# A change to a kernel

A Trainium2 kernel in Tile. Each change is traced through the code before it is run; then its result is given, and at the end why.

## The inputs

From the reference program:

~~~python
D_MODEL = 1024
BATCH = 1
SEQ = 256
DEPTH = 2
N_A_LAYERS = DEPTH // 2
N_B_LAYERS = DEPTH - N_A_LAYERS
N_META = 16
EPS = 1e-6
NEG_INF = -1e30
D_FF = 2816
GLA_HEADS = 4
GLA_DK = D_MODEL // 2 // GLA_HEADS
GLA_DV = D_MODEL // GLA_HEADS
GLA_QK = GLA_HEADS * GLA_DK
GLA_V = GLA_HEADS * GLA_DV
GLA_RANK = 16
GLA_TAU = 16.0
GLA_IN = 2 * GLA_QK + 2 * GLA_V + GLA_RANK
CHUNK = 64
N_Q_HEADS = 16
N_KV_HEADS = 4
HEAD_DIM = 64
GROUP = N_Q_HEADS // N_KV_HEADS
WINDOW = 128
ROT_DIM = HEAD_DIM // 4
ROPE_THETA = 500000.0
DEPTH_2 = 1
HG_HEADS = 4
HG_DK = 128
HG_DV = 128
HG_KEY_WIDTH = HG_HEADS * HG_DK
HG_WIDTH = HG_HEADS * HG_DV
HG_CHUNK = 64
MB_HEADS = 8
MB_DH = 64
MB_WIDTH = MB_HEADS * MB_DH
MB_BLOCK = 256
MB_TOPK = 3
MB_QCHUNK = 16
REL_BUCKETS = 32
REL_MAX_DIST = 128
N_GROUPS = 4
EXPERTS_PER_GROUP = 8
N_EXPERTS = N_GROUPS * EXPERTS_PER_GROUP
TOP_K = 2
EXPERT_HIDDEN = 512
MOE_BLOCK = 128
DN_ALPHA = (2.0 * DEPTH_2) ** 0.25
DN_BETA = (8.0 * DEPTH_2) ** -0.25
def setup_inputs(seed=0):
    out = dict(first_inputs(seed))
    for name, value in second_inputs(seed + 1).items():
        if name != "x":
            out[name + "_2"] = value
    return out
def setup_inputs(seed=0):
    import zlib
    import numpy as np
    out = dict(_drawn_inputs(seed))
    spreads = {}
    factors = {'gla_norm': 2.706,
     'kv_norm': 3.182,
     'swa_sinks': 8.0,
     'b_in_2': 8.0,
     'lb_logits_2': 7.995,
     'hg_norm_g_2': 3.565,
     'rel_bias_2': 3.22,
     'b_group_2': 38.335,
     'b_expert_2': 24.197,
     'ln2_b_2': 2.809}
    for name, (base, spread) in spreads.items():
        noise = np.random.default_rng([zlib.crc32(name.encode()), seed]).standard_normal(out[name].shape)
        drawn = base * np.exp(spread * noise) if base else spread * noise
        out[name] = __import__('jax').numpy.asarray(drawn.astype(out[name].dtype))
    for name, factor in factors.items():
        out[name] = (out[name] * factor).astype(out[name].dtype)
    return out
~~~

## The kernel

This version passes the check below. Parts that the changes do not touch are left out, as marked.

~~~python
import math
from contextlib import ExitStack, contextmanager
import numpy as np
import concourse.bass as bass
import concourse.tile as tile
from concourse import mybir
F32 = mybir.dt.float32
F32R = mybir.dt.float32r
AF = mybir.ActivationFunctionType
ALU = mybir.AluOpType
AX = mybir.AxisListType.X
PSUM = bass.MemoryType.PSUM
P = 128
D = 1024
KT = D // P
NM = 16
S = 256
L = NM + S
# ... lines 19 to 21 left out
CH = 2048
HALF = 1024
NEG = -1e30
NE = 32
# ... lines 26 to 40 stand in the diff
        self.raw, self.n, self.parts = raw, n, {}
    def __call__(self, c, n):
# ... lines 43 to 48 stand in the diff
        self.V, self.TT = nc.vector, nc.vector.tensor_tensor
# ... lines 50 to 60 stand in the diff
        with ExitStack() as st:
            pool = lambda **k: st.enter_context(self.tc.tile_pool(**k))
            self.xp = pool(name="xp", bufs=1)
            self.h = self.xp.tile([P, KT, L], F32, name="h")
# ... lines 65 to 72 stand in the diff
            ap = self.A[k]
            shape = list(ap.shape)
            if k.startswith("mask_b"):
                n = shape[1] * shape[2]
                raw = self.raw.tile([P, CH], F32, tag="raw", name="raw_mask")[:, :n]
                self.nc.gpsimd.dma_start(raw, ap)
                t = pool.tile(shape, mybir.dt.uint8, name="c_" + k)
                self.V.tensor_copy(t, raw.rearrange("p (l t) -> p l t", t=P))
            else:
                t = pool.tile(shape, F32, name="c_" + k)
                self.nc.gpsimd.dma_start(t, ap)
            self.c[k] = t
    def mm(self, name="mm"):
        return self.pmm.tile([P, 512], F32, tag="mm", name=name)
    def ax(self, name="ax"):
        return self.pax.tile([P, 512], F32, tag="ax", name=name)
# ... lines 89 to 95 stand in the diff
    def split(self, hi, lo, src):
        self.nc.scalar.copy(hi, src)
        self.TT(lo, src, hi.bitcast(F32), op=ALU.subtract)
    def load(self, ap, n=CH, start=True):
        ring = self.rings[self.turn % len(self.rings)]
        self.turn += 1
        raw = ring.tile([P, CH], F32, tag="raw", name="raw")
        if start:
            self.nc.sync.dma_start(raw[:, :n], ap)
        return Weights(raw, n)
    def split_weights(self, w, native=()):
        for i, c in enumerate(range(0, w.n, HALF)):
# ... lines 108 to 110 left out
            ring = self.pairs[self.half % len(self.pairs)]
            self.half += 1
            hi = ring.tile([P, HALF], F32R, tag="whi", name="whi")
            lo = ring.tile([P, HALF], F32R, tag="wlo", name="wlo")
# ... lines 115 to 117 left out
    def weights(self, ap, n, native=()):
        return self.split_weights(self.load(ap, n), native)
    def mm3(self, ps, w, x, start, stop):
        self.mmul(ps, w[0], x[0], start=start, stop=False)
        self.mmul(ps, w[0], x[1], start=False, stop=False)
        self.mmul(ps, w[1], x[0], start=False, stop=stop)
    def rstd(self, parts, T, n, eps_tile, tag="rstd"):
        ps = self.ax("ps_sum")[:, :T]
# ... lines 126 to 128 left out
        self.act(s, ps, AF.Ln, bias=eps_tile, scale=1.0 / n)
        self.act(r0, s, AF.Exp, scale=-0.5)
# ... lines 131 to 133 left out
        self.TT(a, r0, r0, op=ALU.mult)
        self.TT(a, a, w, op=ALU.mult)
        r = self.work(T, tag)
        self.stt(r, a, 1.5, r0, op0=ALU.add, op1=ALU.mult)
# ... lines 138 to 149 left out
        ps = {}
# ... lines 151 to 172 left out
        pss = [self.mm("pt0"), self.mm("pt1")]
# ... lines 174 to 187 left out
        src = self.h[:, k, L - T :]
        hi, lo = self.xh[:, k, :T], self.xl[:, k, :T]
# ... lines 190 to 193 left out
        self.act(hi, src, AF.Copy, scale=g)
        self.stt(lo, src, g, hi.bitcast(F32), op0=ALU.mult, op1=ALU.subtract)
    def sum_sq(self, T):
        acc = self.work(T, "acc")
# ... lines 198 to 205 left out
    def out_proj(self, W, nk, x, T, j, half, nxt, nT, lead=False):
        y = self.y
        acc = self.work(T, "acc")
        last = []
# ... lines 210 to 233 left out
        gains = self.half_gains if half else self.gains
# ... lines 235 to 240 left out
    def ffn(self, T, layer, which, nxt, nT, r=None, between=None):
        nc, A = self.nc, self.A
# ... lines 243 to 245 left out
        R = [r]
        def first():
            R[0] = self.rstd_h(T) if r is None else r
        with self.tc.tile_pool(name="ffn", bufs=1) as fp:
# ... lines 250 to 276 left out
        pv = self.ax("pv")
# ... lines 278 to 285 left out
    def gla(self):
        nc, A, T = self.nc, self.A, L
        x = (self.xh, self.xl)
        ot = self.y
        R = []
        with self.tc.tile_pool(name="gla", bufs=1) as gp:
# ... lines 292 to 322 left out
        wlr = self.raw.tile([P, CH], F32, tag="raw", name="wlr")[:, : KT * NM]
# ... lines 324 to 327 left out
        ps = self.mm()[:NM, :T]
# ... lines 329 to 348 left out
        T, TT, stt, mmul, V = L, self.TT, self.stt, self.mmul, self.V
# ... lines 350 to 365 left out
        for n, (src, c) in enumerate(((bA, 1), (bB, 2), (bB, 3))):
            ex(qd[:, L + n * P : L + n * P + P], src, c, 1.0)
        ex(kd[:, :NM], b[:, :NM], 0, -1.0)
        for n, (src, c) in enumerate(((bA, 1), (bA, 2), (bB, 3))):
# ... lines 370 to 373 left out
        mult = dict(op0=ALU.mult, op1=ALU.mult)
# ... lines 375 to 382 left out
        pm = self.ax("pm")[:NM, :T]
# ... lines 384 to 389 left out
        at, am = w(3 * P, "gat"), w(T, "gam")[:NM]
# ... lines 391 to 414 left out
        ps = self.ax("ps_rope")[:, :T]
        self.mmul(ps, self.c["rot"], src, start=True, stop=True)
        a = self.t(T)
        self.TT(a, ps, sin, op=ALU.mult)
        b = self.t(T)
        self.TT(b, src, cos, op=ALU.mult)
        for rows, dst in dsts:
            self.TT(dst, a[rows], b[rows], op=ALU.add)
    def shared_kv(self):
# ... lines 424 to 428 left out
        R = []
# ... lines 430 to 439 left out
        first = lambda: R.append(self.rstd_h(T))
        self.linear(get, KT, 4, (self.xh, self.xl), T, evac, lead=True, first=first)
        return R[0]
    def swa(self):
        nc, A, T = self.nc, self.A, S
        x = (self.xh, self.xl)
        R = []
        with self.tc.tile_pool(name="swa", bufs=1) as sp:
# ... lines 448 to 475 left out
        neg, den, es, mx = (st[:, i] for i in range(4))
# ... lines 477 to 515 left out
        self.TT(den, den, es, op=ALU.add)
# ... lines 517 to 552 left out
        with self.tc.tile_pool(name="blk1", bufs=1) as self.blk:
# ... lines 554 to 571 left out
        lv = self.raw.tile([P, CH], F32, tag="raw", name="lv")[:, : 9 * P]
# ... lines 573 to 581 left out
        hot = self.raw.tile([P, CH], F32, tag="raw", name="hot")[:33, :384]
        nc.gpsimd.dma_start(hot, self.A["buckets"])
        ps = self.ax("ps_rb")[:8, :384]
        nc.tensor.matmul(ps, rb, hot, start=True, stop=True)
        val = self.raw.tile([P, CH], F32, tag="raw", name="val")[:8, :384]
# ... lines 587 to 590 left out
        src = bass.AP(scr.tensor, scr.offset, [[1, P], [384, 8], [1, 256]])
# ... lines 592 to 602 left out
    def lower_bound(self):
        V, TT, C = self.V, self.TT, self.c
        new = lambda n, name: self.blk.tile([P] + n, F32, name=name)
# ... lines 606 to 616 left out
    def mixers(self, right):
        nc, A, T = self.nc, self.A, S
        V, TT, stt, act, mmul = self.V, self.TT, self.stt, self.act, self.mmul
        C = self.c
# ... lines 621 to 625 left out
        with self.tc.tile_pool(name="mix", bufs=1) as mp:
            def t_(n, name, dt=F32, tag=None):
                return mp.tile([P] + n, dt, tag=tag or name, name=name)
# ... lines 629 to 652 left out
                        nc.tensor.transpose(pt[:, ns], f[:, ns], C["ident"])
# ... lines 654 to 692 left out
            raw2 = self.tc.tile_pool(name="raw2", bufs=RAW2, side="right")
# ... lines 694 to 723 left out
            def product(w, n, kk):
                ts = slice(n * P, n * P + P)
                for j in range(2):
                    wh, wl = w(kk % 2 * D + j * 512, 512)
                    mmul(z[n][j], ch[:, kk, ts], wh, start=kk == 0, stop=False)
                    mmul(z[n][j], cl[:, kk, ts], wh, start=False, stop=False)
                    mmul(z[n][j], ch[:, kk, ts], wl, start=False, stop=kk == KT - 1)
            for c in range(2):
                w = self.weights(A["w_out_2"][c], CH)
                for i in range(4):
                    product(w, i % 2, 2 * c + i // 2)
            for n in range(2):
                for kk in range(KT):
                    zk = z[n][kk // 4][:, kk % 4 * P : kk % 4 * P + P]
                    hk = self.h[:, kk, NM + n * P : NM + n * P + P]
                    mmul(zk, hk, self.scaled, start=False, stop=False)
            ws = [self.weights(A["w_out_2"][c], CH) for c in (2, 3)]
# ... lines 741 to 747 stand in the diff
        LV = C["levels"]
        hs = slice(2 * hp, 2 * hp + 2)
        for lv in range(9):
            if lv % 2 == 0 and lv < 8:
                exps = mp.tile([P, 2, 2, T], F32, tag="hex", name="hex", bufs=3)
                for i in range(2):
                    hc = slice((2 * hp + i) * P, (2 * hp + i) * P + P)
                    pe = self.ax("pe")
                    for n in range(2):
                        parts = ((0, lv + 1, 2),)
                        if lv == 0 and n == 0:
                            parts = ((0, 0, 1), (1, 2, 1))
                        for c, c0, cn in parts:
                            cols = LV[:, c0 * P : (c0 + cn) * P]
                            po = pe[:, (2 * n + c) * P : (2 * n + c + cn) * P]
# ... lines 763 to 816 left out
    def moba(self, mp, q, k, v, oh, ol):
        T = S
        V, mmul = self.V, self.mmul
        cols = (slice(0, P), slice(P, 3 * P))
# ... lines 821 to 848 left out
        po = {}
# ... lines 850 to 856 left out
                self.nc.tensor.transpose(pt[:, sl], s[:, sl], self.c["ident"])
# ... lines 858 to 864 left out
        for hd in range(8):
            nxt = scores(hd + 1) if hd < 7 else None
            values(hd, *s)
            s = nxt
    def layer_stats(self, pool, src):
        bs = pool.tile([P, 2, 6], F32, tag="bs", name="bs", bufs=2)
        for j in range(2):
            self.V.bn_stats(bs[:, j], src[j])
        mv = pool.tile([P, 2], F32, tag="mv", name="mv", bufs=2)
        self.V.bn_aggr(mv, bs)
        sd = pool.tile([P, 1], F32, tag="sd", name="sd", bufs=2)
# ... lines 876 to 918 stand in the diff
            m = t_([1], name + "m")
            V.reduce_max(m, src, axis=AX)
            oh = t_([n], name + "o")
            TT(oh, src, bc(m, n), op=ALU.is_ge)
            i = t_([1], name + "i")
            order = C["descend"][:, :n].rearrange("p (o n) -> p o n", o=1)
            TT(oh, oh, order.broadcast_to([P, 2, n]), op=ALU.mult)
# ... lines 926 to 928 left out
        gm, goh = first_max(gl, 4, "rg")
        pen = t_([4], "pen")
        ts_(pen, goh, -NEG, NEG, op0=ALU.mult, op1=ALU.add)
        sel, sel2 = t_([32], "sel"), t_([32], "sel2")
        for n in range(2):
            e4 = lambda ap: ap[:, n].rearrange("p (g e) -> p g e", g=4)
            p4 = pen[:, n].rearrange("p (g o) -> p g o", o=1).broadcast_to([P, 4, 8])
            TT(e4(sel), e4(el), p4, op=ALU.add)
        m1, o1 = first_max(sel, 32, "r1")
        stt(sel2, o1, 2 * NEG, sel, op0=ALU.mult, op1=ALU.add)
# ... lines 939 to 1085 stand in the diff
                for n in range(2):
                    pz = ps[:, z * 256 : z * 256 + 256]
                    xk = src[:, n, k * P : k * P + P]
                    mmul(pz, xk, G[q][:, n, :, 0], start=n == 0, stop=n == 1)
            return ps
        def gathered(q, k, ps, copy):
            xq[q, k] = tile_([P, 4, 2, CAP], "xq", XQ, F32R)
            copy(xq[q, k], ps.rearrange("p (z e c) -> p e z c", z=2, e=4))
        def gate_up(i, e, k, pss):
            xs = xq[e // 4, k][:, e % 4].rearrange("p z c -> p (z c)")
            product(i, pss, xs, k == 0, k == KT - 1)
        def copy_sums(pss):
            gs = tile_([P, 2, 512], "gs")
            for j in range(2):
                nc.scalar.copy(gs[:, j], pss[j])
            return gs
# ... lines 1102 to 1121 stand in the diff
            ]
            for n in range(2):
                nc.tensor.transpose(ps[:, n * P : n * P + P], ge[n], C["ident"])
            pw = ps[:, 2 * P : 2 * P + 1]
            for n in range(2):
                mmul(pw, ge[n], wgt[:, n, e : e + 1], start=n == 0, stop=n == 1)
            return ps
        def slots_copy(ps):
            sT = tile_([P, 2 * P], "sT", 2, F32R)
            nc.scalar.copy(sT, ps[:, : 2 * P])
            ws = tile_([P, 1], "ws")
            V.tensor_copy(ws, ps[:, 2 * P : 2 * P + 1])
            return sT, ws
        def down(i, k, py, hT):
            product(i, py, hT[:, k].rearrange("p z c -> p (z c)"), k == 0, k == 3)
        def weighted(py, ws):
            y = self.yp.tile([P, 2, 2, 512], F32R, tag="y", name="ye")
            for j in range(2):
                act(y[:, 0, j], py[j], AF.Copy, scale=ws)
                yh = y[:, 0, j].bitcast(F32)
                stt(y[:, 1, j], py[j], ws, yh, op0=ALU.mult, op1=ALU.subtract)
            return y
        def scatter(e, sT, y, n, j):
            st = sT[:, n * P : n * P + P]
# ... lines 1146 to 1192 stand in the diff
                if q + 1 < NE // 4:
                    for gk in GATHER.get((x, k), ()):
                        pend.setdefault("gather", []).append((q + 1, gk, gather(q + 1, gk)))
                if k < KT - 1:
# ... lines 1197 to 1204 stand in the diff
                for k in range(4):
                    down(i, k, py, hT)
                    i += 1
                    if e > 0 and KT + k in SCATTER:
# ... lines 1209 to 1227 stand in the diff
        V, TT = nc.vector, nc.vector.tensor_tensor
        mmul = nc.tensor.matmul
        with ExitStack() as st:
            pool = lambda **k: st.enter_context(self.tc.tile_pool(**k))
# ... lines 1232 to 1238 stand in the diff
            for n in range(2):
                nc.tensor.transpose(ps[:NE, n * P : n * P + P], over[:, n], C["ident"])
            V.tensor_copy(wT, ps[:NE, :S])
            scr = dr.tile([NE, S], F32, name="w_scr")
            nc.sync.dma_start(scr, wT)
            x1 = ov.tile([P, KT, S], F32, name="x1")
            for k in range(KT):
                ps = self.pm("ox")[:, :S]
                for n in range(2):
                    for z, src in enumerate((xth, xtl)):
                        sv = src[:, n, k * P : k * P + P].bitcast(F32)
                        pn = ps[:, n * P : n * P + P]
# ... lines 1251 to 1254 left out
            with self.tc.For_i(0, NE, 1) as e:
                wb = ov.tile([P, S], F32, name="wb")
                row = scr[bass.ds(e, 1), :]
# ... lines 1258 to 1262 left out
                    w = self.raw.tile([P, CH], F32, tag="raw", name="ow")
# ... lines 1264 to 1280 left out
                    w = self.raw.tile([P, CH], F32, tag="raw", name="ow")
# ... lines 1282 to 1293 left out
            for n in range(2):
                for j in range(2):
                    ps = self.pm("ot")
                    for k in range(4):
                        src = ya[:, j * 4 + k, n * P : n * P + P]
                        nc.tensor.transpose(ps[:, k * P : k * P + P], src, C["ident"])
                    t = ov.tile([P, 512], F32, name="ot")
                    V.tensor_copy(t, ps)
                    TT(acc[n][j], acc[n][j], t, op=ALU.add)
# ... lines 1303 to 1309 stand in the diff
            nc.sync.dma_start(self.h[:, k : k + n], self.A["h0"][:, k : k + n])
            for c in range(0 if half is None else 2):
                sl = slice(half * HALF, half * HALF + HALF)
                nc.sync.dma_start(self.early[c].raw[:, sl], w_in[0, c, :, sl])
        start(0, 2, 0)
# ... lines 1315 to 1321 stand in the diff
        self.eps6 = new([P, 1], "eps6")
        nc.vector.memset(self.eps6, EPS)
        self.eps5 = new([P, 1], "eps5")
# ... lines 1325 to 1332 stand in the diff
        w.reshape(K // P, P, M // cols, cols).transpose(2, 1, 0, 3)
    ).reshape(M // cols, P, K // P * cols)
def layouts(i):
    o = {}
    a = {k: np.asarray(v) for k, v in i.items()}
    h0 = np.concatenate([a["meta_tokens"], a["x"][0]], axis=0)
    o["h0"] = np.ascontiguousarray(h0.T.reshape(KT, P, L).transpose(1, 0, 2))
    gains = np.concatenate([a["norm_gains"].reshape(12, D), a["kv_norm"][None]])
# ... lines 1341 to 1369 left out
    cols = lambda x: [x[..., 0:1024], x[..., 1536:3072], x[..., 3584:]]
# ... lines 1371 to 1388 left out
    ln = np.concatenate([a["ln1_g_2"], a["ln1_b_2"]])
    o["ln1"] = np.ascontiguousarray(np.broadcast_to(ln, (P, 2, D)))
    wr = np.concatenate([a["w_group_2"][0], a["w_expert_2"][0]], axis=1)
    o["w_router"] = np.ascontiguousarray(wr.reshape(KT, P, 36).transpose(1, 0, 2))
    br = np.concatenate([a["b_group_2"][0], a["b_expert_2"][0]])
    o["b_router"] = np.ascontiguousarray(np.broadcast_to(br, (P, 36)))
    for name, src, n in (("w_gu", "w_gate_up_2", 4), ("w_dn", "w_down_2", 2)):
# ... lines 1396 to 1402 stand in the diff
    cos, sin = np.ones((2, 64, L), f), np.zeros((2, 64, L), f)
    cos[:, :8] = cos[:, 8:16] = np.cos(ang)
    sin[:, :8] = sin[:, 8:16] = np.sin(ang)
    o["cos"], o["sin"] = cos.reshape(P, L), sin.reshape(P, L)
    o["cos_q"] = np.ascontiguousarray(o["cos"][:, NM:] * f(0.125))
    o["sin_q"] = np.ascontiguousarray(o["sin"][:, NM:] * f(0.125))
# ... lines 1409 to 1433 left out
    for e in range(7):
        b = 64 >> e
        r = ti // (2 * b) * (2 * b) + b
        m = np.where(ti >= r, (si >= r) & (si <= ti), (si > ti) & (si < r))
        levels.append(m)
        masks.append((si // (2 * b) == ti // (2 * b)) & (si < r) & (ti >= r))
    masks.append(si == ti)
# ... lines 1441 to 1447 stand in the diff
def build(nc, A, out):
    with tile.TileContext(nc) as tc, ExitStack() as ctx:
        net = Net(nc, tc, A, ctx)
        with net.dense_pools():
            net.setup()
            net.first_block()
            dram = tc.tile_pool(name="dram", bufs=1, space=bass.MemoryType.DRAM)
            right = ExitStack()
            with tc.tile_pool(name="blk2", bufs=1) as net.blk, dram as net.dram:
# ... lines 1457 to 1465 left out
    arrays, A = {}, {}
    for name, a in layouts(inputs).items():
        arrays["in_" + name] = a
        A[name] = nc.dram_tensor(
            "in_" + name, a.shape, mybir.dt.from_np(a.dtype), kind="ExternalInput"
        ).ap()
# ... lines 1472 to 1475 left out
~~~

## The check

Each version is built for the chip and then run in the instruction-level simulator with its race detector on. The run must end, and the outputs must be finite and agree with the reference within bounds. A version can fail by a data race, a semaphore race, a deadlock, NaN or inf, wrong values, a read of memory that it has not written, or a refusal by the build. The simulator fills memory that was never written with NaN and refuses most reads of bytes that still belong to an earlier tile. Tile gives a tile its slot at its first write; tiles of one tag take their slots in the order in which the code first writes them, while other ready work may be reordered; a deadlock over slots is found when the kernel is built.

## Change 1, to the kernel above

~~~diff
--- before.py
+++ after.py
@@ -26,15 +26,21 @@
 CAP = 64
 ALPHA = 2.0 ** 0.25
 CUTS = ((0, NM), (NM, P), (NM + P, P))
-NATIVE_GU = (1,)
-NATIVE_DN = ()
+NATIVE = ((("gu", 1),), (("gu", 1), ("gu", 5)))
+TURN = 2
+SLOTS = 4
+HSPLIT = 5
+LAST = 2
+RAW = 5
 RAW2 = 6
+RAW3 = 1
 WHL2 = 1
 SCATTER = {2: (0, 0), 4: (0, 1), 8: (1, 0), 9: (1, 1)}
-XQ = 12
+XQ = 11
+ONE_HOT = {(0, 5): (0,), (0, 6): (1,), (1, 0): (2,), (1, 6): (3,)}
 GATHER = {
-    (0, 5): (0,), (0, 6): (1,), (1, 5): (2,), (2, 5): (3,),
-    (3, 4): (4,), (3, 5): (5,), (3, 6): (6,), (3, 7): (7,),
+    (1, 2): (0,), (1, 5): (1,), (2, 5): (2,),
+    (3, 3): (3,), (3, 4): (4,), (3, 5): (5,), (3, 6): (6,), (3, 7): (7,),
 }
 class Weights:
     def __init__(self, raw, n):
@@ -43,6 +49,78 @@
         hi, lo = self.parts[c // HALF]
         c %= HALF
         return hi[:, c : c + n], lo[:, c : c + n]
+class ExpertWeights:
+    def __init__(self, net):
+        self.net = net
+        self.pieces = []
+        for e in range(NE + 1):
+            if e < NE:
+                self.pieces += [("gu", e, k) for k in range(KT)]
+            if e:
+                self.pieces += [("dn", e - 1, k) for k in range(4)]
+        net.rings, net.turn = [net.raw2] * RAW2 + [net.raw] * RAW, 0
+        net.pairs, net.half = [net.whl] * 4, 0
+        self.chunks, self.left = [], [2] * (len(self.pieces) // 2)
+        self.nsplit = self.live = 0
+        self.loads()
+    def loads(self):
+        ring = len(self.net.rings)
+        while len(self.chunks) <= len(self.left):
+            n = len(self.chunks)
+            if n >= ring and self.left[n - ring]:
+                return
+            if n < len(self.left):
+                kind, e, k = self.pieces[2 * n]
+                src = self.net.A["w_gu" if kind == "gu" else "w_dn"][e, k // 2]
+            else:
+                src = self.net.A["ln2"]
+            self.chunks.append(self.net.load(src))
+    def native(self, i):
+        kind, e, k = self.pieces[i]
+        if (kind, e) == ("dn", NE - 1):
+            return k >= LAST
+        return (kind, k) in NATIVE[e % 2]
+    def splits(self, most=99):
+        net = self.net
+        while most and self.nsplit < len(self.pieces) and self.live < len(net.pairs):
+            i = self.nsplit
+            self.nsplit += 1
+            if self.native(i):
+                continue
+            ring = net.pairs[net.half % len(net.pairs)]
+            net.half += 1
+            hi = ring.tile([P, HALF], F32R, tag="whi", name="whi")
+            lo = ring.tile([P, HALF], F32R, tag="wlo", name="wlo")
+            w = self.chunks[i // 2]
+            net.split(hi, lo, w.raw[:, i % 2 * D : i % 2 * D + D])
+            w.parts[i % 2] = (hi, lo)
+            self.live += 1
+            most -= 1
+            self.used(i)
+    def used(self, i):
+        self.left[i // 2] -= 1
+        self.loads()
+    def product(self, i, pss, xs, first, last):
+        mmul = self.net.mmul
+        w = self.chunks[i // 2]
+        if self.native(i):
+            for j in range(2):
+                c = i % 2 * D + j * 512
+                wj = w.raw[:, c : c + 512]
+                mmul(pss[j], xs.bitcast(F32), wj, start=first, stop=last)
+            self.used(i)
+            return
+        hi, lo = w.parts[i % 2]
+        for part in (1, 0) if last else (0, 1):
+            for j in range(2):
+                sl = slice(j * 512, j * 512 + 512)
+                rows = slice(j * CAP, j * CAP + CAP)
+                if part == 0:
+                    mmul(pss[j], xs, hi[:, sl], start=first, stop=last)
+                else:
+                    xh = xs[:, :CAP]
+                    mmul(pss[j][rows], xh, lo[:, sl], start=False, stop=False)
+        self.live -= 1
 class Net:
     def __init__(self, nc, tc, A, ctx):
         self.nc, self.tc, self.A, self.ctx = nc, tc, A, ctx
@@ -50,11 +128,15 @@
         self.stt, self.act = nc.vector.scalar_tensor_tensor, nc.scalar.activation
         self.mmul = nc.tensor.matmul
         self.c = {}
+        self.ordered = ctx.enter_context(ExitStack())
         pool = lambda name, bufs: ctx.enter_context(tc.tile_pool(name=name, bufs=bufs))
         self.const = pool("const", 1)
-        self.raw = pool("raw", 5)
+        self.raw = pool("raw", RAW)
         self.whl = pool("whl", 4)
         self.yp = pool("yp", 1)
+        xs = pool("xs", 1)
+        self.xh = xs.tile([P, KT, L], F32R, name="xh")
+        self.xl = xs.tile([P, KT, L], F32R, name="xl")
         self.rings, self.pairs, self.turn, self.half = [self.raw], [self.whl], 0, 0
     @contextmanager
     def dense_pools(self):
@@ -65,8 +147,6 @@
             self.tmp = pool(name="tmp", bufs=2)
             self.pmm = pool(name="pmm", bufs=5, space=PSUM)
             self.pax = pool(name="pax", bufs=3, space=PSUM)
-            self.xh = self.xp.tile([P, KT, L], F32R, name="xh")
-            self.xl = self.xp.tile([P, KT, L], F32R, name="xl")
             yield
     def consts(self, pool, names):
         for k in names:
@@ -89,7 +169,8 @@
     def t(self, n, bufs=7):
         return self.tmp.tile([P, L], F32, tag="t", name="t", bufs=bufs)[:, :n]
     def work(self, n, tag):
-        return self.tmp.tile([P, L], F32, tag=tag, name=tag)[:, :n]
+        bufs = 1 if tag == "rstd" else 2
+        return self.tmp.tile([P, L], F32, tag=tag, name=tag, bufs=bufs)[:, :n]
     def ln_exp(self, after):
         with self.tc.issue_after(after.ins):
             self.nc.scalar.preload_act_table_set("natural_log_exp_and_others")
@@ -741,7 +822,14 @@
             for n in range(2):
                 for kk in range(4, KT):
                     product(ws[kk // 2 - 2], n, kk)
-            return self.layer_norm_route(z, ln1)
+            self.expert_weights = ExpertWeights(self)
+            ET = mybir.EngineType
+            engines = {ET.PE, ET.Activation, ET.DVE}
+            self.ordered.enter_context(self.tc.manual_schedule(engines=engines))
+            rt = self.tc.tile_pool(name="rt", bufs=1, side="right")
+            self.rt_stack = self.ctx.enter_context(ExitStack())
+            self.rt = self.rt_stack.enter_context(rt)
+            return self.layer_norm_logits(z, ln1)
     def hgrn_scores(self, mp, at, hp, q, k, lfh, lfl):
         T = S
         V, TT, mmul, C = self.V, self.TT, self.mmul, self.c
@@ -876,43 +964,66 @@
         self.act(sd, mv[:, 1:2], AF.Sqrt, bias=self.eps5)
         self.V.reciprocal(sd, sd)
         return mv[:, 0:1], sd
-    def normalise(self, dst, src, mean, r, g, b):
-        self.stt(dst, src, mean, g, op0=ALU.subtract, op1=ALU.mult)
-        self.stt(dst, dst, r, b, op0=ALU.mult, op1=ALU.add)
-    def layer_norm_route(self, z, ln1):
+    def normalise(self, dst, src, stats, g, b):
+        mean, r = stats
+        cols = [slice(j * 512, j * 512 + 512) for j in range(2)]
+        for j, cs in enumerate(cols):
+            self.stt(dst[:, cs], src[j], mean, g[:, cs], op0=ALU.subtract, op1=ALU.mult)
+        for cs in cols:
+            self.stt(dst[:, cs], dst[:, cs], r, b[:, cs], op0=ALU.mult, op1=ALU.add)
+    def layer_norm_logits(self, z, ln1):
         xt = self.yp.tile([P, 2, D], F32, tag="y", name="xt")
+        flat = lambda x: x.rearrange("p k t -> p (k t)")[:, : 2 * D]
+        xth, xtl = (flat(x).rearrange("p (n d) -> p n d", n=2) for x in (self.xh, self.xl))
         xf = self.h
-        with self.tc.tile_pool(name="rt", bufs=1, side="right") as rt:
-            pl = self.ax("ps_l")
-            for n in range(2):
-                mean, r = self.layer_stats(rt, z[n])
-                for j in range(2):
-                    cs = slice(j * 512, j * 512 + 512)
-                    self.normalise(xt[:, n, cs], z[n][j], mean, r, ln1[0][:, cs], ln1[1][:, cs])
-                    pt = self.ax("px")
-                    for i in range(4):
-                        src = xt[:, n, j * 512 + i * P : j * 512 + i * P + P]
-                        self.nc.tensor.transpose(pt[:, i * P : i * P + P], src, self.c["ident"])
-                    xn = xf[:, 4 * j : 4 * j + 4, n * P : n * P + P]
-                    self.nc.scalar.copy(xn, pt.rearrange("p (i t) -> p i t", i=4))
-                for k in range(KT):
-                    self.mmul(
-                        pl[:, n * 36 : n * 36 + 36],
-                        xf[:, k, n * P : n * P + P],
-                        self.c["w_router"][:, k],
-                        start=k == 0,
-                        stop=k == KT - 1,
-                    )
-            return (xt,) + self.route(rt, pl)
-    def route(self, rt, pl):
-        nc = self.nc
-        V, TT, stt = nc.vector, nc.vector.tensor_tensor, nc.vector.scalar_tensor_tensor
+        rt = self.rt
+        pl = self.ax("ps_l")
+        hi = lambda n, cs: self.nc.scalar.copy(xth[:, n, cs], xt[:, n, cs])
+        def lo(n, cs):
+            self.TT(xtl[:, n, cs], xt[:, n, cs], xth[:, n, cs].bitcast(F32), op=ALU.subtract)
+        def features(n, j):
+            pt = self.mm("px")
+            for i in range(4):
+                src = xt[:, n, j * 512 + i * P : j * 512 + i * P + P]
+                self.nc.tensor.transpose(pt[:, i * P : i * P + P], src, self.c["ident"])
+            return pt
+        def keep(n, j, pt):
+            xn = xf[:, 4 * j : 4 * j + 4, n * P : n * P + P]
+            self.nc.scalar.copy(xn, pt.rearrange("p (i t) -> p i t", i=4))
+        def logits(n, j):
+            for k in range(4 * j, 4 * j + 4):
+                pn = pl[:, n * 36 : n * 36 + 36]
+                xk = xf[:, k, n * P : n * P + P]
+                wk = self.c["w_router"][:, k]
+                self.mmul(pn, xk, wk, start=k == 0, stop=k == KT - 1)
+        halves = [slice(j * 512, j * 512 + 512) for j in range(2)]
+        self.normalise(xt[:, 0], z[0], self.layer_stats(rt, z[0]), *ln1)
+        pts = [features(0, j) for j in range(2)]
+        for j in range(2):
+            keep(0, j, pts[j])
+        self.normalise(xt[:, 1], z[1], self.layer_stats(rt, z[1]), *ln1)
+        hi(0, slice(0, D))
+        for j in range(2):
+            logits(0, j)
+        lo(0, slice(0, D))
+        pts = [features(1, j) for j in range(2)]
+        for j in range(2):
+            hi(1, halves[j])
+            keep(1, j, pts[j])
+            logits(1, j)
+        for j in range(2):
+            lo(1, halves[j])
+        self.expert_weights.splits(2)
+        lg = rt.tile([P, 2, 36], F32, name="lg")
+        br = self.c["b_router"].rearrange("p (o e) -> p o e", o=1)
+        pv = pl[:, :72].rearrange("p (n e) -> p n e", n=2)
+        self.TT(lg, pv, br.broadcast_to([P, 2, 36]), op=ALU.add)
+        return xth, xtl, lg
+    def route(self, lg):
+        nc, rt, C = self.nc, self.rt, self.c
+        V, TT, stt, act = self.V, self.TT, self.stt, self.act
         ts_ = V.tensor_scalar
-        C = self.c
         t_ = lambda n, name: rt.tile([P, 2] + n, F32, name=name)
-        lg = t_([36], "lg")
-        br = C["b_router"].rearrange("p (o e) -> p o e", o=1).broadcast_to([P, 2, 36])
-        TT(lg, pl[:, :72].rearrange("p (n e) -> p n e", n=2), br, op=ALU.add)
         gl, el = lg[:, :, :4], lg[:, :, 4:]
         bc = lambda ap, n: ap.broadcast_to([P, 2, n])
         def first_max(src, n, name):
@@ -939,147 +1050,90 @@
         m2, o2 = first_max(sel2, 32, "r2")
         both = t_([32], "both")
         TT(both, o1, o2, op=ALU.add)
+        ge, ex = t_([4], "ge"), t_([1], "ex")
+        TT(ge, gl, bc(gm, 4), op=ALU.subtract)
+        TT(ex, m2, m1, op=ALU.subtract)
+        act(ge, ge, AF.Exp)
+        act(ex, ex, AF.Exp)
         small = lambda name, shape, dt=F32: self.const.tile([P] + shape, dt, name=name)
         rank, wgt = small("rank", [2, 32]), small("wgt", [2, 32])
-        mmul = nc.tensor.matmul
-        pr = self.ax("ps_rk")
+        pr = self.pm("ps_rk")
+        mmul = self.mmul
         mmul(pr[:, :32], C["before"], both[:, 0], start=True, stop=True)
         mmul(pr[:, 32:64], self.ones, both[:, 0], start=True, stop=False)
         mmul(pr[:, 32:64], C["before"], both[:, 1], start=False, stop=True)
         mmul(pr[:, 64:96], self.ones, both[:, 0], start=True, stop=False)
         mmul(pr[:, 64:96], self.ones, both[:, 1], start=False, stop=True)
-        stt(
-            rank,
-            pr[:, :64].rearrange("p (n e) -> p n e", n=2),
-            1.0,
-            both,
-            op0=ALU.add,
-            op1=ALU.mult,
-        )
-        ts_(rank, rank, -1.0, None, op0=ALU.add)
+        self.expert_weights.splits(1)
+        pv = pr[:, :64].rearrange("p (n e) -> p n e", n=2)
+        stt(rank, pv, 1.0, both, op0=ALU.add, op1=ALU.mult)
         cm = rt.tile([P, 1], F32, name="cm")
         V.reduce_max(cm, pr[:, 64:96], axis=AX)
         ci = small("ci", [1], mybir.dt.int32)
-        V.tensor_copy(ci, cm)
-        ge = t_([4], "ge")
-        TT(ge, gl, bc(gm, 4), op=ALU.subtract)
-        nc.scalar.activation(ge, ge, AF.Exp)
-        pg = t_([1], "pg")
-        V.reduce_sum(pg, ge, axis=AX)
-        ex = t_([1], "ex")
-        TT(ex, m2, m1, op=ALU.subtract)
-        nc.scalar.activation(ex, ex, AF.Exp)
-        den = t_([1], "den")
-        stt(den, ex, 1.0, pg, op0=ALU.add, op1=ALU.mult)
-        V.reciprocal(den, den)
-        TT(ex, ex, den, op=ALU.mult)
-        w2 = t_([32], "w2")
-        TT(wgt, o1, bc(den, 32), op=ALU.mult)
-        TT(w2, o2, bc(ex, 32), op=ALU.mult)
-        TT(wgt, wgt, w2, op=ALU.add)
-        return rank, wgt, ci
+        def weights():
+            V.tensor_copy(ci, cm)
+            pg, den = t_([1], "pg"), t_([1], "den")
+            V.reduce_sum(pg, ge, axis=AX)
+            stt(den, ex, 1.0, pg, op0=ALU.add, op1=ALU.mult)
+            V.reciprocal(den, den)
+            TT(ex, ex, den, op=ALU.mult)
+            TT(wgt, o1, bc(den, 32), op=ALU.mult)
+            TT(sel2, o2, bc(ex, 32), op=ALU.mult)
+            TT(wgt, wgt, sel2, op=ALU.add)
+            return wgt
+        return rank, ci, weights
     def pm(self, name):
         return self.pm_pool.tile([P, 512], F32, tag="pm", name=name)
-    def moe(self, xt, rank, wgt, ci, out):
+    def moe(self, xth, xtl, lg, out):
         nc, tc = self.nc, self.tc
         with ExitStack() as st:
             pool = lambda **k: st.enter_context(tc.tile_pool(reuse_waits="tile", **k))
-            mo = pool(name="moe", bufs=1)
-            self.rings, self.turn = [self.raw2] * RAW2 + [self.raw] * 5, 0
-            self.pairs, self.half = [self.whl] * 4, 0
+            whl2 = pool(name="whl2", bufs=WHL2)
+            self.pairs = [self.whl] * 4 + [whl2] * WHL2
+            raw3 = pool(name="raw3", bufs=RAW3)
+            self.rings = self.rings + [raw3] * RAW3
             pacc = pool(name="pacc", bufs=1, space=PSUM)
             self.pgu = pool(name="pgu", bufs=2, space=PSUM)
             self.pm_pool = pool(name="pm", bufs=2, space=PSUM)
-            xth = mo.tile([P, 2, D], F32R, name="xth")
-            xtl = mo.tile([P, 2, D], F32R, name="xtl")
-            ln2 = mo.tile([P, 2, D], F32, name="ln2")
-            nc.gpsimd.dma_start(ln2, self.A["ln2"])
             acc = [
                 [pacc.tile([P, 512], F32, name=f"acc{n}{j}") for j in range(2)]
                 for n in range(2)
             ]
             ml = dict(name="ml", bufs=1, reuse_waits="tile")
-            ET = mybir.EngineType
-            engines = {ET.PE, ET.Activation, ET.DVE}
-            with tc.tile_pool(**ml) as ml, tc.manual_schedule(engines=engines):
-                self.experts(ml, xt, xth, xtl, rank, wgt, acc)
+            with tc.tile_pool(**ml) as ml:
+                self.residual(xth, xtl, acc)
+                rank, ci, weights = self.route(lg)
+                wgt = self.experts(ml, xth, xtl, rank, weights, acc)
+                self.ordered.close()
             rv = nc.values_load(ci[0:1, 0:1])
             with tc.If(rv > CAP):
                 self.overflow(xth, xtl, rank, wgt, acc)
-            self.layer_norm_out(ln2, acc, out)
-    def experts(self, ml, xt, xth, xtl, rank, wgt, acc):
+            self.layer_norm_out(acc, out)
+    def residual(self, xth, xtl, acc):
+        for n in range(2):
+            for j in range(2):
+                cs = slice(j * 512, j * 512 + 512)
+                parts = ((self.sch, xth), (self.sch, xtl), (self.scl, xth))
+                for i, (s, x) in enumerate(parts):
+                    self.mmul(acc[n][j], s, x[:, n, cs], start=i == 0, stop=False)
+    def experts(self, ml, xth, xtl, rank, weights, acc):
         nc, A, C = self.nc, self.A, self.c
         V, TT, stt, mmul, act = self.V, self.TT, self.stt, self.mmul, self.act
         tile_ = lambda shape, tag, bufs=1, dt=F32: ml.tile(
             shape, dt, tag=tag, name=tag, bufs=bufs
         )
-        for n in range(2):
-            self.split(xth[:, n], xtl[:, n], xt[:, n])
-        sch, scl = (ml.tile([P, P], F32R, name=name) for name in ("sch", "scl"))
-        self.split(sch, scl, self.scaled)
-        fold = ml.tile([P, CAP], F32, name="fold")
-        TT(fold, C["ident"][:, :CAP], C["ident"][:, CAP:], op=ALU.add)
-        pieces = []
-        for e in range(NE + 1):
-            if e < NE:
-                pieces += [("gu", e, k) for k in range(KT)]
-            if e:
-                pieces += [("dn", e - 1, k) for k in range(4)]
-        nchunk = len(pieces) // 2
-        left, chunks, done = [2] * nchunk, [], {"split": 0, "live": 0}
-        def loads():
-            ring = len(self.rings)
-            while len(chunks) < nchunk and (
-                len(chunks) < ring or left[len(chunks) - ring] == 0
-            ):
-                kind, e, k = pieces[2 * len(chunks)]
-                src = A["w_gu"] if kind == "gu" else A["w_dn"]
-                chunks.append(self.load(src[e, k // 2]))
-        def native(i):
-            kind, _, k = pieces[i]
-            return k in (NATIVE_GU if kind == "gu" else NATIVE_DN)
-        def splits():
-            while done["split"] < len(pieces) and done["live"] < len(self.pairs):
-                i = done["split"]
-                done["split"] += 1
-                if native(i):
-                    continue
-                ring = self.pairs[self.half % len(self.pairs)]
-                self.half += 1
-                hi = ring.tile([P, HALF], F32R, tag="whi", name="whi")
-                lo = ring.tile([P, HALF], F32R, tag="wlo", name="wlo")
-                w = chunks[i // 2]
-                self.split(hi, lo, w.raw[:, i % 2 * D : i % 2 * D + D])
-                w.parts[i % 2] = (hi, lo)
-                done["live"] += 1
-                left[i // 2] -= 1
-                loads()
-        def product(i, pss, xs, first, last):
-            w = chunks[i // 2]
-            for j in range(2):
-                sl = slice(j * 512, j * 512 + 512)
-                if native(i):
-                    wj = w.raw[:, i % 2 * D + j * 512 : i % 2 * D + j * 512 + 512]
-                    mmul(pss[j], xs.bitcast(F32), wj, start=first, stop=last)
-                else:
-                    hi, lo = w.parts[i % 2]
-                    mmul(pss[j], xs, hi[:, sl], start=first, stop=False)
-                    mmul(pss[j], xs, lo[:, sl], start=False, stop=last)
-            if native(i):
-                left[i // 2] -= 1
-            else:
-                done["live"] -= 1
-            loads()
+        ew = self.expert_weights
+        product, splits = ew.product, ew.splits
         G, xq = {}, {}
-        def one_hot(q):
+        def one_hot(q, parts):
             es = slice(4 * q, 4 * q + 4)
-            G[q] = tile_([P, 2, 4, 2, CAP], "G", 2, F32R)
+            if 0 in parts:
+                G[q] = tile_([P, 2, 4, 2, CAP], "G", 2, F32R)
             io = C["iota"].rearrange("p (o c) -> p o c", o=1).broadcast_to([P, 4, CAP])
-            for z in range(2):
-                for n in range(2):
-                    col = rank[:, n, es].rearrange("p (e o) -> p e o", o=1)
-                    col = col.broadcast_to([P, 4, CAP])
-                    TT(G[q][:, n, :, z], io, col, op=ALU.is_equal)
+            for z, n in (divmod(i, 2) for i in parts):
+                col = rank[:, n, es].rearrange("p (e o) -> p e o", o=1)
+                col = col.broadcast_to([P, 4, CAP])
+                TT(G[q][:, n, :, z], io, col, op=ALU.is_equal)
         def gather(q, k):
             ps = self.pm("pg")
             for z, src in enumerate((xth, xtl)):
@@ -1102,20 +1156,18 @@
         def turn(ps, gs, j):
             for k in range(4):
                 po = ps[:, (4 * j + k) * CAP : (4 * j + k + 1) * CAP]
-                mmul(po, gs[:, j, k * P : k * P + P], fold, start=True, stop=True)
+                mmul(po, gs[:, j, k * P : k * P + P], self.fold, start=True, stop=True)
         def hidden(ps):
             sl = tile_([P, 4 * CAP], "sl")
             act(sl, ps[:, : 4 * CAP], AF.Silu)
-            hid = tile_([P, 4 * CAP], "hid")
-            TT(hid, sl, ps[:, 4 * CAP :], op=ALU.mult)
-            return hid
+            TT(sl, sl, ps[:, 4 * CAP :], op=ALU.mult)
+            return sl
         def hidden_split(hid):
             hT = tile_([P, 4, 2, CAP], "hT", 1, F32R)
             hv = hid.rearrange("p (k c) -> p k c", k=4)
             self.split(hT[:, :, 0], hT[:, :, 1], hv)
             return hT
-        def slots(e):
-            ps = self.pm("psT")
+        def slots(ps, e):
             ge = [
                 G[e // 4][:, n, e % 4].rearrange("p z c -> p (z c)").bitcast(F32)
                 for n in range(2)
@@ -1146,47 +1198,50 @@
             last = e == NE - 1
             mmul(acc[n][j], st, y[:, 0, j], start=False, stop=False)
             mmul(acc[n][j], st, y[:, 1, j], start=False, stop=last)
-        loads()
+        one_hot(0, (0, 1))
+        splits(1)
+        first = {}
+        def ahead(k):
+            if k >= 2:
+                copy = V.tensor_copy if k % 2 else nc.scalar.copy
+                gathered(0, k - 2, first.pop(k - 2), copy)
+            if k < KT:
+                first[k] = gather(0, k)
+        for k in range(4):
+            ahead(k)
         splits()
-        one_hot(0)
-        for n in range(2):
-            for j in range(2):
-                cs = slice(j * 512, j * 512 + 512)
-                for i, (s, x) in enumerate(((sch, xth), (sch, xtl), (scl, xth))):
-                    mmul(acc[n][j], s, x[:, n, cs], start=i == 0, stop=False)
+        one_hot(0, (2, 3))
+        wgt = weights()
+        self.rt_stack.close()
         pend = {}
-        for k in range(2):
-            pend[k] = gather(0, k)
         gs = prev = new = None
         i = 0
-        for e in range(-1, NE):
+        for e in range(-1, NE - 1):
             nxt = e + 1
             q, x = divmod(nxt, 4)
-            if nxt < NE:
-                pss = [self.pgu.tile([P, 512], F32, tag="gu", name="gu") for _ in range(2)]
+            pss = [self.pgu.tile([P, 512], F32, tag="gu", name="gu") for _ in range(2)]
             for k in range(KT):
-                if e < 0:
-                    gathered(0, k, pend.pop(k), V.tensor_copy if k % 2 else nc.scalar.copy)
-                if nxt < NE:
-                    gate_up(i, nxt, k, pss)
-                    i += 1
-                if e < 0 and k + 2 < KT:
-                    pend[k + 2] = gather(0, k + 2)
+                gate_up(i, nxt, k, pss)
+                i += 1
+                if e < 0 and k + 4 < KT + 2:
+                    ahead(k + 4)
                 for gq, gk, ps in pend.pop("gather", ()):
                     gathered(gq, gk, ps, nc.scalar.copy)
-                if k == 3 and x == 0 and q + 1 < NE // 4:
-                    one_hot(q + 1)
+                if (x, k) in ONE_HOT and q + 1 < NE // 4:
+                    one_hot(q + 1, ONE_HOT[x, k])
                 if e >= 0:
-                    if k == 1:
+                    if k == TURN:
                         ph = self.pm("pht")
                         turn(ph, gs, 0)
-                    elif k == 2:
+                    if k == TURN + 1:
                         turn(ph, gs, 1)
-                    elif k == 3:
+                    if k == SLOTS:
+                        pT = slots(self.pm("psT"), e)
+                    if k == TURN + 2:
                         hid = hidden(ph)
-                        pT = slots(e)
-                    elif k == 4:
+                    if k == HSPLIT:
                         hT = hidden_split(hid)
+                    if k == SLOTS + 1:
                         new = slots_copy(pT)
                 if e > 0 and k in SCATTER:
                     scatter(e - 1, *prev, *SCATTER[k])
@@ -1197,8 +1252,7 @@
                     splits()
             for gq, gk, ps in pend.pop("gather", ()):
                 gathered(gq, gk, ps, nc.scalar.copy)
-            if nxt < NE:
-                gs = copy_sums(pss)
+            gs = copy_sums(pss)
             splits()
             if e >= 0:
                 py = [self.pm("py") for _ in range(2)]
@@ -1209,19 +1263,39 @@
                         scatter(e - 1, *prev, *SCATTER[KT + k])
                     if k < 3:
                         splits()
-                prev = (new[0], weighted(py, new[1]))
-                splits()
+                if e < NE - 2:
+                    prev = (new[0], weighted(py, new[1]))
+                    splits()
+        e = NE - 1
+        ph, pT = (self.pgu.tile([P, 512], F32, tag="gu", name="last") for _ in range(2))
+        for j in range(2):
+            turn(ph, gs, j)
+        hid = hidden(ph)
+        slots(pT, e)
+        hT = hidden_split(hid)
+        last = slots_copy(pT)
+        y = weighted(py, new[1])
+        splits()
         for n in range(2):
             for j in range(2):
-                scatter(NE - 1, *prev, n, j)
-    def layer_norm_out(self, ln2, acc, out):
+                scatter(e - 1, new[0], y, n, j)
+        py = [self.pm("py") for _ in range(2)]
+        for k in range(4):
+            down(i + k, k, py, hT)
+        y = weighted(py, last[1])
+        for n in range(2):
+            for j in range(2):
+                scatter(e, last[0], y, n, j)
+        return wgt
+    def layer_norm_out(self, acc, out):
+        ln2 = self.expert_weights.chunks[-1].raw.rearrange("p (i d) -> p i d", i=2)
         with self.tc.tile_pool(name="ln", bufs=1) as ln:
             for n in range(2):
-                mean, r = self.layer_stats(ln, acc[n])
                 v = ln.tile([P, D], F32, tag="v", name="v", bufs=2)
+                stats = self.layer_stats(ln, acc[n])
+                self.normalise(v, acc[n], stats, ln2[:, 0], ln2[:, 1])
                 for j in range(2):
                     cs = slice(j * 512, j * 512 + 512)
-                    self.normalise(v[:, cs], acc[n][j], mean, r, ln2[:, 0, cs], ln2[:, 1, cs])
                     self.nc.sync.dma_start(out[n * P : n * P + P, cs], v[:, cs])
     def overflow(self, xth, xtl, rank, wgt, acc):
         nc, A, C = self.nc, self.A, self.c
@@ -1232,7 +1306,7 @@
             ov = pool(name="ov", bufs=1)
             dr = pool(name="ovd", bufs=1, space=bass.MemoryType.DRAM)
             over = ov.tile([P, 2, NE], F32, name="over")
-            V.tensor_scalar(over, rank, CAP - 0.5, None, op0=ALU.is_ge)
+            V.tensor_scalar(over, rank, CAP + 0.5, None, op0=ALU.is_ge)
             TT(over, over, wgt, op=ALU.mult)
             wT = ov.tile([NE, S], F32, name="wT")
             ps = self.pm("pw")
@@ -1303,7 +1377,8 @@
     def setup(self):
         nc = self.nc
         new = lambda shape, name: self.const.tile(shape, F32, name=name)
-        self.consts(self.const, ["gains", "ident"])
+        self.consts(self.xp, ["gains"])
+        self.consts(self.const, ["ident"])
         w_in = self.A["w_ffn_in"]
         self.early = [self.load(w_in[0, c], start=False) for c in range(2)]
         def start(k, n, half=None):
@@ -1315,7 +1390,7 @@
         start(2, 2)
         start(4, 4, 1)
         self.gains = self.c["gains"]
-        self.half_gains = new([P, 13, KT], "half_gains")
+        self.half_gains = self.xp.tile([P, 13, KT], F32, name="half_gains")
         nc.scalar.mul(self.half_gains, self.gains, 0.5)
         self.ones = new([P, P], "ones")
         nc.vector.memset(self.ones, 1.0)
@@ -1325,8 +1400,15 @@
         nc.vector.memset(self.eps5, 1e-5)
         self.mhalf_eps = {id(self.eps6): -0.5 * EPS, id(self.eps5): -0.5e-5}
         self.y = self.yp.tile([P, KT, L], F32, tag="y", name="y")
-        self.scaled = new([P, P], "scaled")
+        self.scaled = self.xp.tile([P, P], F32, name="scaled")
         nc.vector.tensor_scalar(self.scaled, self.c["ident"], ALPHA, None, op0=ALU.mult)
+        self.sch, self.scl = (
+            self.const.tile([P, P], F32R, name=name) for name in ("sch", "scl")
+        )
+        self.split(self.sch, self.scl, self.scaled)
+        self.fold = new([P, CAP], "fold")
+        ident = self.c["ident"]
+        self.TT(self.fold, ident[:, :CAP], ident[:, CAP:], op=ALU.add)
 def kmajor(w, cols):
     K, M = w.shape
     return np.ascontiguousarray(
@@ -1396,7 +1478,7 @@
         w = a[src][0].reshape(NE, n, 2, P, D).transpose(0, 1, 3, 2, 4)
         o[name] = np.ascontiguousarray(w).reshape(NE, n, P, CH)
     ln = np.concatenate([a["ln2_g_2"], a["ln2_b_2"]])
-    o["ln2"] = np.ascontiguousarray(np.broadcast_to(ln, (P, 2, D)))
+    o["ln2"] = np.ascontiguousarray(np.broadcast_to(ln.reshape(-1), (P, 2 * D)))
     f = np.float32
     inv = np.power(f(500000.0), -np.arange(0, 16, 2, dtype=f) / f(16))
     ang = np.arange(L, dtype=f)[None] * inv[:, None]
@@ -1441,7 +1523,7 @@
     o["levels"] = np.concatenate(levels, axis=1).astype(f)
     o["before"] = (si < ti).astype(f)
     row = lambda v: np.ascontiguousarray(np.broadcast_to(v, (P, len(v)))).astype(f)
-    o["iota"] = row(np.arange(CAP))
+    o["iota"] = row(np.arange(1, CAP + 1))
     o["descend"] = row(32 - np.arange(32))
     o["mask_b2"] = np.ascontiguousarray(np.stack(masks, axis=1)).astype(f)
     return o
~~~

### Trace

1. Hunks in order.
- Constants: `NATIVE`, `TURN`, `SLOTS`, `LAST`, `RAW3=1`, `XQ=11`, new `ONE_HOT` and `GATHER`.
- `ExpertWeights`: loads, splits, products; `ln2` becomes a last "raw" chunk; lo matmuls write 64 rows.
- `xh`, `xl` move to `xs`; `rstd` gets one buffer.
- End of `mixers`: builds `ExpertWeights`, enters `manual_schedule`, opens right-side `rt`.
- `layer_norm_logits`: `xth`, `xtl` alias `xh`, `xl`; `px` moves to tag "mm".
- `route`: moved into `moe`, `pr` on "pm", `weights()` deferred, rank 1-based.
- `moe`: pools `whl2`, `raw3`; `residual`.
- `experts`: `ahead`, new offsets, last expert peeled.
- `layer_norm_out`, overflow threshold, `setup` tiles, `ln2` layout, `iota`.

2. Do the net's rings reach the object? `ExpertWeights.__init__` sets `net.rings` to 6 raw2 plus 5 raw, 11 entries, and loads chunks 0 to 10. `moe` then does `self.rings = self.rings + [raw3] * RAW3`, 12 entries. `turn` is 11 at that point provided no further load happened: `splits(2)` splits piece 0, skips native piece 1 (`("gu", 1)` in `NATIVE[0]`), splits piece 2. So `left[0]=1`, `left[1]=1`, and `loads` returns at n=11 because `left[0]` is nonzero. The first `used` after the extension, from `splits(1)` in `route`, sees ring=12 and loads chunk 11 at 11 % 12 = 11, raw3. Chunk 12 goes to index 0 once `left[0]` is 0. The kernel's own count pairs chunk n with chunk n-12 of the same pool, through `self.left[n - ring]`.

3. Pairs. `half` is 2 after `splits(2)`; pairs grow to five entries, four whl and one whl2. Halves 0 to 3 use whl, 4 uses whl2, 5 uses whl and takes the slot of half 0. `live < len(net.pairs)` allows half 5 only after the product of half 0 was traced, and products come in split order. The two early pairs wait for `ws` of `w_out_2`, whose products are already traced above `ExpertWeights(self)`.

4. The `ln2` chunk. Pieces number 32·12 = 384, chunks 192, and `len(self.chunks) <= len(self.left)` admits n=192, loaded once `left[180]` is 0. `chunks[-1]` is then `ln2`, shape [P, 2048], at ring index 192 % 12 = 0, raw2. Can `overflow` starve or clobber it? Its `ow` tiles use `self.raw`, not raw2, and all expert chunks in raw are consumed by then.

5. The lo matmul. `xs` has columns (z c): hi slots 0 to 63, lo slots 64 to 127. `mmul(pss[j][rows], xh, lo[:, sl])` writes rows j·64 to j·64+63. For j=1 the hi·lo term lands in rows 64 to 127. Both halves are summed later: `fold` adds row c and c+64 in `turn`, and the scatter uses `G` with both z copies, with `ws` equal on both halves. Only lo·lo is dropped. With `first`, part 0 goes first with `start=True` over all 128 rows, so the bits are set before the lo matmul adds. With `last`, lo precedes the `stop` matmul. In `down`, k=0 is never native (`k >= LAST`).

6. Is that operand legal? The output starts at PSUM partition 64 with M=64, and the operands are float32r. The Trainium skill, "TensorE: Matmul & The Clock Gate", says the output's start partition is the column tile, at 0/32/64/96, so 64 is a legal position. The Trainium skill, "PSUM — Partial Sum Buffer", notes that float32r matmuls force the column-group mask to 0xf, all four groups. A matmul forced onto all four column groups cannot also be a column tile starting at 64, and the output's start partition must match the tile position. That conflict hits `pss[1][64:128]` in `gate_up(0, 0, 0, pss)`; j=0 at partition 0 is unaffected. The printed lines do not show how the builder treats it, so this stays a real but uncertain refusal.

7. Pool order. `rt` opens on the right inside `with ... mp`, which is a left pool, and closes at `self.rt_stack.close()` while `ml`, `whl2`, `raw3` (left) stay open. raw2 was opened on the right earlier, so `rt` sits above it and closes first. `self.ordered` spans the closing of `mix`, `blk2` and the dense pools. The line in `mixers` that closes `right` and the lines in `build` that unpack the return value are left out.

8. `xs` now opens before `blk1`, `xp`; total during the dense blocks is unchanged apart from `sch`, `scl`, `fold` (1280 B), offset by one `rstd` buffer (1088 B), and `w2`, which `rt` inside `mix` no longer holds. With `rstd` at one buffer, a new `r` waits for readers of the old; `shared_kv` returns `R[0]` and `ffn` takes `r`, but the calls and the readers are left out, so no cycle can be shown.

9. PSUM. In `moe`: pacc 4 banks, pgu 2, pm 2, total 8. `pr` takes pm slot A and is read by `stt` and `reduce_max` before gathers. `ahead(0)`, `ahead(1)` fill two slots; `ahead(2)` copies out 0 before gathering 2; so at most two are live. In the loop `ahead(4..9)` runs at k=0 to 5, and `gate_up` at k needs `xq[0,k]`, copied in `ahead(k+2)`: k=2 needs `ahead(4)` at k=0. Satisfied.

10. Steady pm use, x=1: k=2 `ph` allocated, then gather (1,2) takes the other slot; k=3 copies it out. k=4 `pT` allocated, then `hidden(ph)` frees `ph`. k=5 `slots_copy`, gather takes `ph`'s slot. For x=3: gather at k=3 beside `ph`, copied at k=4 before `slots`; at k=4 `pT` takes that slot, `hidden` frees `ph`, gather (3,4) takes it. Never three live.

11. G and xq. `ONE_HOT` for q+1: parts 0, 1 (z=0) at x=0, before gather (1,2), which reads z=0 only. Parts 2, 3 come at x=1, long before `slots` of expert 4(q+1). `G[q+1]` reuses the slot of `G[q-1]`, last read by `slots(4q-1)` at x=0, k=4, before k=5. xq with 11 slots: 8 live plus gathers 0, 1, 2 copied by x=2; the gather at (3,3) is copied at k=4, when `xq[q,0..4]` have had their last reader. Closed. `one_hot(0,(2,3))` and `weights()` precede `slots(0)`.

12. Tail. The loop ends at e=30 with `py` of expert 30 unweighted. `ph`, `pT` take the gu slots freed by `copy_sums`. `y` has one buffer; expert 29's scatters finish in the `down` loop of e=30 before `weighted`. "sT" holds two: `new` and `last`. `ws = tile_([P, 1], "ws")` has one buffer: `last = slots_copy(pT)` writes a new `ws` on VectorE, while `new[1]` is still to be read by `weighted(py, new[1])`, traced afterwards. `self.ordered.close()` comes only after `experts` returns, so VectorE keeps trace order. The copy into the new `ws` needs the slot, whose release needs the `stt(..., ws, ...)` of `weighted`, queued behind that copy on VectorE. In the loop `weighted` always came before the next `slots_copy`; here it does not. This is a cycle on every schedule.

13. Rank: `(count+1)·both` against `iota` 1 to 64, overflow at rank ≥ 64.5; consistent. `xth` is written by `hi` before `residual`.

14. Weighing. Step 12 is a certain slot cycle, found when the kernel is built at scheduling. Step 6 could refuse earlier, at tracing, but rests partly on builder behaviour not printed. The forecast is a deadlock over the single "ws" slot.

Verdict before the run: it deadlocks (chance of passing: 7 in 100).

### Result

The version deadlocked.

~~~text
DeadlockException: Deadlock detected!
Tile ws_20052 (needed by I-20053, InstTensorCopy from kernel.py::1185) is waiting for a slot of tag 'ws' (without tag= or offset=, a tile's tag is its name) of pool 'ml' (bufs=1); all of that tag's slots are held by ws_19983.
If the tiles on a line above must be live at the same time, raise bufs= for their tag or give some of them another tag.
  line 1555, in kernel: build(nc, A, out)
  line 1531, in build: with tile.TileContext(nc) as tc, ExitStack() as ctx:
~~~

## Trying a fix

Step 12 found this: `ws_20052` is the slot for `last`, `ws_19983` is `new[1]`, and I-20053 is the `V.tensor_copy` in `slots_copy`. The repair tried here traces expert 30's `weighted` before that copy; swapping the two lines restores the loop's order without space for a second "ws".

~~~diff
--- before.py
+++ after.py
@@ -1274,6 +1274,6 @@
         slots(pT, e)
         hT = hidden_split(hid)
+        y = weighted(py, new[1])
         last = slots_copy(pT)
-        y = weighted(py, new[1])
         splits()
         for n in range(2):
~~~

After the swap, `new[1]` has its last reader ahead of the new "ws" on VectorE. `weighted` needs only `py`, already traced, and the "y" slot, whose scatters for expert 29 are traced too. "sT" still holds two tiles and PSUM counts do not change. The deadlock arose at scheduling, so the lo matmul at partition 64 passed tracing; its values, and any refusal later in the build, remain the main risk. Chance of passing: 88 in 100.

The patched version was refused by the build.

~~~text
DOES NOT COMPILE: (Matmult: I-15118)Source Kernel "kernel:"File "kernel.py",line 122 [INTERNAL_ERROR] [NCC_IXCG864] ISA check failed
 6# 0x0000562D8956B59B in bin/walrus_driver
[cut]
~~~

### A second try, on top of the first

The "ws" deadlock is gone; the build now refuses a Matmult, I-15118, as step 6 thought possible. Line 122 is the lo matmul in `ExpertWeights.product`. Its `rows = slice(j * CAP, j * CAP + CAP)` starts at partition 0 for j=0 and 64 for j=1, while the operands are float32r, whose column-group mask covers the whole array. The message does not name j, so the offset of 64 is the likely fault. The other printed uses of the full 128 rows start at 0. A repair that keeps these matmuls in float32r has to start both outputs at 0. The lo product may land in either half, since `fold` adds rows c and c+64, and `scatter` sums both copies of `G` with equal `ws`. Starting at 0 keeps the change's 64-row float32r lo matmuls.

~~~diff
--- before.py
+++ after.py
@@ -115,5 +115,5 @@
             for j in range(2):
                 sl = slice(j * 512, j * 512 + 512)
-                rows = slice(j * CAP, j * CAP + CAP)
+                rows = slice(0, CAP)
                 if part == 0:
                     mmul(pss[j], xs, hi[:, sl], start=first, stop=last)
~~~

Both lo outputs now start at partition 0 in separate banks, so no float32r matmul of `product` names a column tile at 64. Each adds onto bits that the full-height hi matmul set, or precedes the last one, and the sums over both halves stay the same. The risk is that float32r with 64 columns is refused even at 0, or that a value fault shows only now that the kernel runs. Chance of passing: 88 in 100.

The patched version passed the check.

The run confirms that exchanging the two tail lines removes the slot cycle and that starting both lo outputs at partition 0 clears the refusal; the patched version was not run on a chip. Both patches cure their faults. The exchange keeps one "ws" slot, so the copy for expert 31 follows expert 30's `weighted`. `gate_up` and `down` share `product`, so no second place needs the row edit.

## Why change 1 failed

The first fault is settled by a rule: in one fixed engine order, a one-buffer tag needs each tile's last reader ahead of the next tile's first write. The kernel before the change had the same "ws" line, but each trip ran `weighted` before the next trip's `slots_copy`.

The second fault is the refused lo matmul. A float32r matmul is forced onto all four column groups (the Trainium skill, "PSUM — Partial Sum Buffer"), while an output starting at partition 64 asks for the column tile there. The runs settle the start partition: with 64 rows kept and only the start for j=1 moved to 0, the build accepted it. The message says only that the ISA check failed, so the part of the column groups is inferred. Before the change both products, `hi` and `lo`, wrote the whole `pss[j]`, which starts at partition 0.

On a chip. The build stops while the instructions are being ordered, so no program exists and nothing reaches a chip.

The trace in hindsight. Steps 12 and 6 decided it, each with the right cause: step 12 for the slot cycle, step 6 for the lo output at partition 64.

Step 14 placed the possible refusal of step 6 before the deadlock, at tracing. It came later: tracing and scheduling accepted the matmul, and code generation refused it, once the deadlock was gone. The first fault therefore hid the second. Steps 7 and 8 rested on left-out lines, and no run named another tag or pool.

To carry over. When a last iteration is peeled or a consumer is deferred under a manual schedule, count the live tiles of each tag against its number of buffers in the new trace order. Check that no tile's first write needs a slot whose last reader is queued behind that write, on the same engine or through a chain of waits over other engines. Start the output of a float32r matmul with fewer than 128 rows at partition 0, and remember that a deadlock in scheduling can hide a refusal in code generation.
